# A change to a kernel

A Trainium2 kernel in Tile. Each change is traced through the code before it is run; then its result is given, and at the end why.

## The inputs

From the reference program:

~~~python
D_MODEL = 1024
BATCH = 1
SEQ = 1024
DEPTH = 1
N_META = 16
HEAD_DIM = 64
MIX_WIDTH = D_MODEL
W_A = MIX_WIDTH // 2
W_B = MIX_WIDTH - W_A
N_HEADS_A = W_A // HEAD_DIM
N_HEADS_B = W_B // HEAD_DIM
CONV_A_WIDTH = 3
CONV_B_WIDTH = 31
IN_PROJ_WIDTH = 3 * W_A + 2 * W_B
D_FF = ((8 * D_MODEL // 3 + 255) // 256) * 256
RMS_EPS = 1e-6
LN_EPS = 1e-5
kernel_name = "hybrid_shortconv_conformer_block"
_drawn_inputs = setup_inputs
def setup_inputs(seed: int = 0) -> dict:
    key = jax.random.key(seed)
    ks = jax.random.split(key, 20)
    f32 = jnp.float32
    def nrm(k, shape, scale):
        return jax.random.normal(k, shape, f32) * scale
    def gain(k, n):
        return jnp.ones((DEPTH, n), f32) + 0.05 * jax.random.normal(k, (DEPTH, n), f32)
    return {
        "x": jax.random.normal(ks[0], (BATCH, SEQ, D_MODEL), f32),
        "meta_tokens": nrm(ks[1], (N_META, D_MODEL), 1.0),
        "pre_mix_norm": gain(ks[2], D_MODEL),
        "w_in": nrm(ks[3], (DEPTH, D_MODEL, IN_PROJ_WIDTH), D_MODEL ** -0.5),
        "conv_a_w": nrm(ks[4], (DEPTH, CONV_A_WIDTH, W_A), CONV_A_WIDTH ** -0.5),
        "conv_b_w": nrm(ks[5], (DEPTH, CONV_B_WIDTH, W_B), CONV_B_WIDTH ** -0.5),
        "conv_b_bias": nrm(ks[6], (DEPTH, W_B), 0.02),
        "ln_b_gain": gain(ks[7], W_B),
        "ln_b_bias": nrm(ks[8], (DEPTH, W_B), 0.02),
        "w_out": nrm(ks[9], (DEPTH, MIX_WIDTH, D_MODEL), MIX_WIDTH ** -0.5),
        "post_mix_norm": gain(ks[10], D_MODEL),
        "pre_ffn_norm": gain(ks[11], D_MODEL),
        "w_gate": nrm(ks[12], (DEPTH, D_MODEL, D_FF), D_MODEL ** -0.5),
        "w_up": nrm(ks[13], (DEPTH, D_MODEL, D_FF), D_MODEL ** -0.5),
        "w_down": nrm(ks[14], (DEPTH, D_FF, D_MODEL), D_FF ** -0.5),
        "post_ffn_norm": gain(ks[15], D_MODEL),
    }
def setup_inputs(seed=0):
    import zlib
    import numpy as np
    out = dict(_drawn_inputs(seed))
    spreads = {}
    factors = {'conv_b_bias': 3.372, 'ln_b_bias': 6.503}
    for name, (base, spread) in spreads.items():
        noise = np.random.default_rng([zlib.crc32(name.encode()), seed]).standard_normal(out[name].shape)
        drawn = base * np.exp(spread * noise) if base else spread * noise
        out[name] = __import__('jax').numpy.asarray(drawn.astype(out[name].dtype))
    for name, factor in factors.items():
        out[name] = (out[name] * factor).astype(out[name].dtype)
    return out
~~~

## The kernel

This version passes the check below.

~~~python
from contextlib import ExitStack
import concourse.bass as bass
import concourse.tile as tile
from concourse import mybir
from concourse.masks import make_identity
from concourse._compat import with_exitstack
F32 = mybir.dt.float32
F32R = mybir.dt.float32r
I32 = mybir.dt.int32
AF = mybir.ActivationFunctionType
ALU = mybir.AluOpType
PSUM = bass.MemoryType.PSUM
P = 128
D = 1024
SEQ = 1024
META = 16
PAD = 4
TT = PAD + META + SEQ
T3 = TT // 3
CA = 3
CB = 31
TC = SEQ + CA - 1
C3 = TC // 3
G0 = CB - 1 - META - PAD
DFF = 2816
KD = D // P
NF = DFF // P
NP = NF // 2
HALF = SEQ // 2
RMS_EPS = 1e-6
LN_EPS = 1e-5
MAGIC = 1597463007.0
RSCALE = -1.0 / 8192.0
LOW = 2000
HEAD = (1, 6, 7, 7)
O_MIX = 0
O_CA = O_MIX + KD
O_CB = O_CA + 4 * CA
O_CBB = O_CB + 4 * CB
O_LG = O_CBB + 4
O_LB = O_LG + 4
NPAR = O_LB + 4
@with_exitstack
def hybrid_block(ctx: ExitStack, tc: tile.TileContext, xT, x, w_in, w_out, w_gate, w_up, w_down, par, g_post, g_ffn, g_out, out):
    nc = tc.nc
    const = ctx.enter_context(tc.tile_pool(name="const", bufs=1))
    dram = ctx.enter_context(tc.tile_pool(name="dram", bufs=1, space=bass.MemoryType.DRAM))
    wp = ctx.enter_context(tc.tile_pool(name="wp", bufs=3))
    xg = ctx.enter_context(tc.tile_pool(name="xg", bufs=8))
    sm = ctx.enter_context(tc.tile_pool(name="sm", bufs=2))
    tp = ctx.enter_context(tc.tile_pool(name="tp", bufs=5))
    pa = ExitStack()
    aux = pa.enter_context(tc.tile_pool(name="aux", bufs=2, space=PSUM))
    ident = const.tile([P, P], F32, name="ident")
    make_identity(nc, ident)
    pw = aux.tile([P, 512], F32, tag="a", name="warm")
    for i in range(12):
        nc.tensor.matmul(pw[:, :P], ident, ident, start=True, stop=True)
    ones = const.tile([P, P], F32, name="ones")
    nc.vector.memset(ones, 1.0 / 512.0)
    pr = const.tile([P, NPAR], F32, name="pr")
    def big(name, dt=F32R, pool=None):
        return (pool or xg).tile([P, 2 * TT if pool is None else 4 * HALF], dt, tag="x", name=name)
    def blocks(t):
        return t[:, : 4 * HALF].rearrange("p (a b) -> p a b", a=4)
    def load_unit(src, name):
        ws = wp.tile([P, D], F32, tag="ws", name=f"ws_{name}", bufs=3)
        nc.sync.dma_start(ws, src)
        return ws
    def split_unit(ws, name, eng=None):
        wh = wp.tile([P, D], F32R, tag="wh", name=f"wh_{name}")
        wl = wp.tile([P, D], F32R, tag="wl", name=f"wl_{name}")
        nc.scalar.copy(wh, ws)
        (eng or nc.gpsimd).tensor_tensor(wl, ws, wh.bitcast(F32), op=ALU.subtract)
        return wh, wl
    def unit(src, name, eng=None):
        return split_unit(load_unit(src, name), name, eng)
    def mm3(o, lh, ll, rh, rl, start, stop, again=False):
        nc.tensor.matmul(o, lh, rh, start=start, stop=False, skip_group_check=again)
        nc.tensor.matmul(o, lh, rl, start=False, stop=False, skip_group_check=again)
        nc.tensor.matmul(o, ll, rh, start=False, stop=stop, skip_group_check=again)
    def rsqrt_n(ss, inv_n, eps, n, name, more=None):
        v = sm.tile([P, 16], F32, tag="v", name=f"v_{name}")
        b = sm.tile([P, 16], I32, tag="b", name=f"b_{name}")
        s = sm.tile([P, 16], F32, tag="s", name=f"s_{name}")
        t = sm.tile([P, 16], F32, tag="tt", name=f"t_{name}")
        v, b, s, t = v[:, :n], b[:, :n], s[:, :n], t[:, :n]
        nc.vector.tensor_scalar(v, ss, inv_n, eps, op0=ALU.mult, op1=ALU.add)
        if more is not None:
            nc.vector.tensor_scalar(v, more, inv_n, v, op0=ALU.mult, op1=ALU.add)
        nc.vector.tensor_scalar(b, v.bitcast(I32), 1, None, op0=ALU.logical_shift_right)
        nc.vector.tensor_scalar(s.bitcast(I32), b, -1.0, MAGIC, op0=ALU.mult, op1=ALU.add)
        for k in (3.0, 12.0, 768.0):
            if n == 1:
                nc.vector.tensor_scalar(t, s, v, s, op0=ALU.mult, op1=ALU.mult)
            else:
                nc.vector.tensor_tensor(t, s, s, op=ALU.mult)
                nc.vector.tensor_tensor(t, t, v, op=ALU.mult)
            nc.vector.scalar_tensor_tensor(s, t, k, s, op0=ALU.subtract, op1=ALU.mult)
        return s
    p1 = ExitStack()
    ya = ExitStack()
    yap = ya.enter_context(tc.tile_pool(name="yap", bufs=8, side="right"))
    gp = p1.enter_context(tc.tile_pool(name="gp", bufs=4))
    ct = p1.enter_context(tc.tile_pool(name="ct", bufs=2))
    ps1 = p1.enter_context(tc.tile_pool(name="ps1", bufs=2, space=PSUM))
    def units_in(m):
        return w_in[m]
    M_B, M_C, M_H, M_V, M_G = 0, 4, 8, 12, 16
    nc.scalar.dma_start(pr, par)
    xhb = [big(f"xh{j}").rearrange("p (a b) -> p a b", a=2) for j in range(4)]
    xlb = [big(f"xl{j}").rearrange("p (a b) -> p a b", a=2) for j in range(4)]
    for t in xhb + xlb:
        nc.gpsimd.memset(t[:, :, :PAD].bitcast(F32), 0.0)
    xh = [xhb[k // 2][:, k % 2, :] for k in range(KD)]
    xl = [xlb[k // 2][:, k % 2, :] for k in range(KD)]
    def load_x(k):
        t = tp.tile([P, TT], F32, tag="t", name=f"xs{k}")[:, PAD:]
        nc.sync.dma_start(t, xT[k])
        return t
    w0 = {}
    for n in ("g0", "v0"):
        w0[n] = [wp.tile([P, D], dt, tag=tag, name=f"{tag}_in_{n}", bufs=3) for dt, tag in ((F32, "ws"), (F32R, "wh"), (F32R, "wl"))]
    def load_w0(n, m, c):
        nc.sync.dma_start(w0[n][0][:, c], units_in(m)[:, c])
    def split_w0(n, c):
        ws, wh, wl = w0[n]
        nc.scalar.copy(wh[:, c], ws[:, c])
        nc.vector.tensor_tensor(wl[:, c], ws[:, c], wh[:, c].bitcast(F32), op=ALU.subtract)
    sa = [gp.tile([P, G0 + TT], F32, tag="g", name=f"sa{j}")[:, G0 + PAD :] for j in range(2)]
    def split_x(k):
        h, l, t = xh[k][:, PAD:], xl[k][:, PAD:], xs[k]
        g = pr[:, O_MIX + k : O_MIX + k + 1]
        nc.scalar.activation(h, t, AF.Copy, scale=g)
        nc.vector.scalar_tensor_tensor(l, t, g, h.bitcast(F32), op0=ALU.mult, op1=ALU.subtract)
    def square_x(k):
        t = xs[k]
        if k < 2:
            nc.scalar.activation(sa[k], t, AF.Square)
        else:
            nc.scalar.activation(t, t, AF.Square)
            j = int(k in (3, 5))
            (nc.vector, nc.gpsimd)[j].tensor_tensor(sa[j], sa[j], t, op=ALU.add)
    xs = {}
    cut = [slice(0, 2 * P), slice(2 * P, D)]
    for j in range(2):
        load_w0("g0", M_G, cut[j])
        xs[j] = load_x(j)
        load_w0("v0", M_V, cut[j])
    for k in range(2, KD):
        xs[k] = load_x(k)
    for j in range(2):
        split_w0("g0", cut[j])
        split_x(j)
        split_w0("v0", cut[j])
    for k in range(KD):
        if k >= 2:
            split_x(k)
        square_x(k)
    wg0, wv0 = w0["g0"][1:], w0["v0"][1:]
    pg0 = ps1.tile([P, 3, 512], F32, tag="p", name="p_g0")
    pv0 = ps1.tile([P, 3, 512], F32, tag="p", name="p_v0")
    def mm_k(p, w, k, t0, n, parts):
        ks = slice(k * P, (k + 1) * P)
        for j in range(parts):
            ts_ = slice(t0 + j * n, t0 + (j + 1) * n)
            mm3(p[:, j, :n], w[0][:, ks], w[1][:, ks], xh[k][:, ts_], xl[k][:, ts_], k == 0, k == KD - 1)
    for k in range(KD):
        mm_k(pg0, wg0, k, 0, T3, 3)
        mm_k(pv0, wv0, k, 0, T3, 3)
    NT = SEQ // P
    ss = aux.tile([P, 512], F32, tag="a", name="ss_x")
    nc.vector.tensor_tensor(sa[0], sa[0], sa[1], op=ALU.add)
    for i in range(NT + 1):
        c = slice(META + i * P, META + (i + 1) * P) if i < NT else slice(0, META)
        nc.tensor.matmul(ss[: c.stop - c.start, i : i + 1], sa[0][:, c], ones[:, :1], start=True, stop=True)
    sx = sm.tile([P, 16], F32, tag="sx", name="sx")
    nc.gpsimd.memset(sx, 1.0)
    nc.vector.tensor_copy(sx[:, :NT], ss[:, :NT])
    nc.vector.tensor_copy(sx[:META, NT : NT + 1], ss[:META, NT : NT + 1])
    rx = rsqrt_n(sx[:, : NT + 1], 512.0 / D, RMS_EPS, NT + 1, "x")
    rB = gp.tile([P, TT], F32, tag="rB", name="rB", bufs=1)
    nc.gpsimd.memset(rB[:, :PAD], 0.0)
    for i0, i1 in ((NT, NT + 1), (0, 4), (4, 8)):
        pb = aux.tile([P, 512], F32, tag="a", name=f"pb_x{i0}")
        for i in range(i0, i1):
            n = P if i < NT else META
            nc.tensor.transpose(pb[:, (i - i0) * P : (i - i0) * P + n], rx[:n, i : i + 1].broadcast_to([n, P]), ident[:n, :n])
        n = META if i0 == NT else 512
        o = PAD if i0 == NT else PAD + META + i0 * P
        nc.scalar.activation(rB[:, o : o + n], pb[:, :n], AF.Copy, scale=RSCALE)
    r2 = gp.tile([P, TT], F32, tag="r2", name="r2", bufs=1)
    nc.gpsimd.tensor_tensor(r2, rB, rB, op=ALU.mult)
    rB3 = rB.rearrange("p (a b) -> p a b", a=3)
    gpad = []
    def glu(a, pgt, pvt, first):
        sg = tp.tile([P, TT], F32, tag="t", name=f"sg{a}")
        sg3 = sg.rearrange("p (a b) -> p a b", a=3)
        if first:
            nc.scalar.copy(sg3, pgt[:, :, :T3])
            vs = tp.tile([P, TT], F32, tag="t", name=f"vs{a}")
            nc.scalar.copy(vs.rearrange("p (a b) -> p a b", a=3), pvt()[:, :, :T3])
            nc.vector.tensor_tensor(sg, sg, rB, op=ALU.mult)
        else:
            nc.vector.tensor_tensor(sg3, pgt[:, :, :T3], rB3, op=ALU.mult)
        nc.scalar.activation(sg, sg, AF.Sigmoid)
        nc.gpsimd.tensor_tensor(sg, sg, rB, op=ALU.mult)
        gt = gp.tile([P, G0 + TT], F32, tag="g", name=f"g{a}")
        nc.gpsimd.memset(gt[:, :G0], 0.0)
        if first:
            nc.vector.tensor_tensor(gt[:, G0:], vs, sg, op=ALU.mult)
        else:
            nc.vector.tensor_tensor(gt[:, G0:].rearrange("p (a b) -> p a b", a=3), pvt()[:, :, :T3], sg3, op=ALU.mult)
        gpad.append(gt)
    z = [gp.tile([P, SEQ], F32, tag="z", name=f"z{a}") for a in range(4)]
    wb = lambda a, j: pr[:, O_CB + a * CB + j : O_CB + a * CB + j + 1]
    def conv_head(a):
        nc.scalar.activation(z[a], gpad[a][:, 0:SEQ], AF.Identity, scale=wb(a, 0), bias=pr[:, O_CBB + a : O_CBB + a + 1])
        for j in range(1, HEAD[a]):
            t = ct.tile([P, SEQ], F32, tag="ct", name=f"ct{a}{j}")
            nc.scalar.activation(t, gpad[a][:, j : j + SEQ], AF.Copy, scale=wb(a, j))
            nc.gpsimd.tensor_tensor(z[a], z[a], t, op=ALU.add)
    def conv_tail(pieces, psum=True):
        if psum:
            acc = [aux.tile([P, 512], F32, tag="a", name=f"acc{a}{hf}") for a, hf in pieces]
        else:
            acc = [z[a][:, hf * HALF : (hf + 1) * HALF] for a, hf in pieces]
        first = min(HEAD[a] for a, hf in pieces)
        for j in range(first, CB):
            for (a, hf), p in zip(pieces, acc):
                if j < HEAD[a]:
                    continue
                o = z[a][:, hf * HALF : (hf + 1) * HALF]
                s = gpad[a][:, hf * HALF + j : hf * HALF + j + HALF]
                nc.vector.scalar_tensor_tensor(o if j == CB - 1 else p, s, wb(a, j), o if j == HEAD[a] else p, op0=ALU.mult, op1=ALU.add)
    yh, yl = [None] * 8, [None] * 8
    yb = {}
    def chunk_sum(t, src):
        nc.vector.tensor_tensor(t, src(0), src(1), op=ALU.add)
        nc.vector.tensor_tensor(t, t, src(2), op=ALU.add)
        nc.vector.tensor_tensor(t, t, src(3), op=ALU.add)
        return t
    def spread(col, name):
        pb = aux.tile([P, 512], F32, tag="a", name=f"pb_{name}")
        for i in range(4):
            nc.tensor.transpose(pb[:, i * P : (i + 1) * P], col[:, i : i + 1].broadcast_to([P, P]), ident)
        return pb
    def layer_norm(hf):
        hs = slice(hf * HALF, (hf + 1) * HALF)
        zs = chunk_sum(ct.tile([P, SEQ], F32, tag="ct", name=f"zs{hf}")[:, :HALF], lambda a: z[a][:, hs])
        pm = aux.tile([P, 512], F32, tag="a", name=f"pm{hf}")
        nc.tensor.matmul(pm, ones, zs, start=True, stop=True)
        sq = [ct.tile([P, SEQ], F32, tag="ct", name=f"sq{hf}{i}") for i in range(2)]
        for a in range(4):
            nc.vector.tensor_tensor(z[a][:, hs], z[a][:, hs], pm, op=ALU.subtract)
            nc.scalar.activation(sq[a // 2][:, (a % 2) * HALF : (a % 2 + 1) * HALF], z[a][:, hs], AF.Square)
        vs = chunk_sum(sq[0][:, :HALF], lambda a: sq[a // 2][:, (a % 2) * HALF : (a % 2 + 1) * HALF])
        pst = aux.tile([P, 512], F32, tag="a", name=f"pst{hf}")
        for i in range(4):
            nc.tensor.matmul(pst[:, i : i + 1], vs[:, i * P : (i + 1) * P], ones[:, :1], start=True, stop=True)
        var = sm.tile([P, 16], F32, tag="var", name=f"var{hf}")
        nc.vector.tensor_copy(var[:, :4], pst[:, :4])
        r = rsqrt_n(var[:, :4], 1.0, LN_EPS, 4, f"ln{hf}")
        pv = spread(r, f"r{hf}")
        for a in range(4):
            if yh[4 + a] is None:
                if a % 2 == 0:
                    for j in "hl":
                        yb[j] = big(f"yb{j}{a}")[:, : 2 * SEQ].rearrange("p (a b) -> p a b", a=2)
                yh[4 + a] = yb["h"][:, a % 2, :]
                yl[4 + a] = yb["l"][:, a % 2, :]
            zz = z[a][:, hs]
            nc.vector.scalar_tensor_tensor(zz, zz, RSCALE, pv, op0=ALU.mult, op1=ALU.mult)
            nc.scalar.activation(zz, zz, AF.Silu, scale=pr[:, O_LG + a : O_LG + a + 1], bias=pr[:, O_LB + a : O_LB + a + 1])
            nc.scalar.copy(yh[4 + a][:, hs], zz)
            nc.vector.tensor_tensor(yl[4 + a][:, hs], zz, yh[4 + a][:, hs].bitcast(F32), op=ALU.subtract)
    def later():
        return tc.high_priority(offset=-LOW)
    glu(0, pg0, lambda: pv0, True)
    with later():
        conv_head(0)
    def proj(m, name, t0, n, parts):
        w = unit(units_in(m), name)
        p = ps1.tile([P, 3, 512], F32, tag="p", name=f"p_{name}")
        for k in range(KD):
            mm_k(p, w, k, t0, n, parts)
        return p
    def background(a):
        with later():
            conv_head(a)
            if a == 1:
                conv_tail([(0, 0), (0, 1)])
            elif a == 2:
                conv_tail([(1, 0), (2, 0)])
            elif a == 3:
                conv_tail([(3, 0), (1, 1)])
    for a in range(1, 4):
        pgt = proj(M_G + a, f"in_g{a}", 0, T3, 3)
        glu(a, pgt, lambda: proj(M_V + a, f"in_v{a}", 0, T3, 3), False)
        background(a)
    T0 = PAD + META
    rC = r2[:, T0 - CA + 1 :]
    rS = rB[:, T0:]
    for a in range(4):
        pc = proj(M_C + a, f"in_c{a}", T0 - CA + 1, C3, 3)
        cs = tp.tile([P, TT], F32, tag="t", name=f"cs{a}")[:, :TC]
        cs3 = cs.rearrange("p (a b) -> p a b", a=3)
        nc.scalar.copy(cs3, pc[:, :, :C3])
        nc.gpsimd.tensor_tensor(cs, cs, rC, op=ALU.mult)
        ph = proj(M_H + a, f"in_h{a}", T0 - CA + 1, C3, 3)
        nc.vector.tensor_tensor(cs3, ph[:, :, :C3], cs3, op=ALU.mult)
        wa = lambda j: pr[:, O_CA + a * CA + j : O_CA + a * CA + j + 1]
        cv = tp.tile([P, TT], F32, tag="t", name=f"cv{a}")[:, :SEQ]
        nc.scalar.activation(cv, cs[:, 0:SEQ], AF.Copy, scale=wa(0))
        for j in range(1, CA):
            u = tp.tile([P, TT], F32, tag="t", name=f"u{a}{j}")[:, :SEQ]
            nc.scalar.activation(u, cs[:, j : j + SEQ], AF.Copy, scale=wa(j))
            nc.gpsimd.tensor_tensor(cv, cv, u, op=ALU.add)
        nc.gpsimd.tensor_tensor(cv, cv, rS, op=ALU.mult)
        pb = proj(M_B + a, f"in_b{a}", T0, HALF, 2)
        cv2 = cv.rearrange("p (a b) -> p a b", a=2)
        nc.vector.tensor_tensor(cv2, pb[:, 0:2, :], cv2, op=ALU.mult)
        h = yap.tile([P, SEQ], F32R, tag="y", name=f"yh{a}")
        l = yap.tile([P, SEQ], F32R, tag="y", name=f"yl{a}")
        nc.scalar.copy(h, cv)
        nc.vector.tensor_tensor(l, cv, h.bitcast(F32), op=ALU.subtract)
        yh[a], yl[a] = h, l
        if a == 1:
            layer_norm(0)
            with later():
                conv_tail([(2, 1), (3, 1)], psum=False)
    gB = {}
    for name, src in (("post", g_post), ("ffn", g_ffn)):
        t = tp.tile([P, TT], F32, tag="t", name=f"gB_{name}")[:, :D]
        nc.scalar.dma_start(t, src.broadcast_to([P, D]))
        nc.scalar.mul(t, t, RSCALE)
        gB[name] = t
    layer_norm(1)
    p1.close()
    bp = ctx.enter_context(tc.tile_pool(name="bp", bufs=2))
    p2 = ExitStack()
    hp = p2.enter_context(tc.tile_pool(name="hp", bufs=4))
    ps2 = pa.enter_context(tc.tile_pool(name="ps2", bufs=6, space=PSUM))
    jp = ya.enter_context(tc.tile_pool(name="jp", bufs=2))
    hd = [dram.tile([P, D], F32, tag=f"hd{i}", name=f"hd{i}") for i in range(KD)]
    def leave_psum(i, p):
        jk = jp.tile([P, D], F32, tag="jk", name=f"jk{i}")
        s1 = sm.tile([P, 16], F32, tag="s1", name=f"s1_{i}", bufs=3)
        for q in range(2):
            d = slice(q * 512, (q + 1) * 512)
            sq = jp.tile([P, 512], F32, tag="sq", name=f"sq{i}{q}")
            nc.scalar.activation(sq, p[q], AF.Square, accum_out=s1[:, q : q + 1])
            nc.vector.tensor_tensor(jk[:, d], p[q], gB["post"][:, d], op=ALU.mult)
        return jk, s1
    def post_mix(i, jk, s1):
        h = hp.tile([P, D], F32, tag="h", name=f"h{i}")
        nc.sync.dma_start(h, x[i * P : (i + 1) * P, :])
        r1 = rsqrt_n(s1[:, 0:1], 1.0 / D, RMS_EPS, 1, f"pm{i}", s1[:, 1:2])
        nc.vector.scalar_tensor_tensor(h, jk, r1, h, op0=ALU.mult, op1=ALU.add)
        nc.sync.dma_start(hd[i], h)
        return h
    raw = {}
    def ffn_norm(i, h):
        n = tp.tile([P, TT], F32, tag="t", name=f"hn{i}")[:, :D]
        s2 = sm.tile([P, 16], F32, tag="s2", name=f"s2_{i}")
        nc.scalar.activation(n, h, AF.Square, accum_out=s2[:, 0:1])
        r2 = rsqrt_n(s2[:, 0:1], 1.0 / D, RMS_EPS, 1, f"pf{i}")
        nc.vector.scalar_tensor_tensor(n, h, r2, gB["ffn"], op0=ALU.mult, op1=ALU.mult)
        return n
    def turn(i, n):
        c = slice((i % 4) * P, (i % 4 + 1) * P)
        for q in range(2):
            pt = aux.tile([P, 512], F32, tag="a", name=f"pt{i}_{q}")
            for k in range(4):
                nc.tensor.transpose(pt[:, k * P : (k + 1) * P], n[:, (4 * q + k) * P : (4 * q + k + 1) * P], ident)
            p4 = pt.rearrange("p (a b) -> p a b", a=4)
            nc.scalar.copy(raw[q, i // 4][:, :, c], p4)
            if (q, i // 4) == (0, 0):
                nc.vector.tensor_copy(B11[0][:, :, c], p4)
                nc.vector.tensor_tensor(B11[1][:, :, c], p4, B11[0][:, :, c].bitcast(F32), op=ALU.subtract)
    B11 = [blocks(big(f"B11{j}", pool=bp)) for j in "hl"]
    for q, t in ((0, 0), (1, 1), (0, 1), (1, 0)):
        raw[q, t] = blocks(big(f"raw{q}{t}", F32))
    for grp in ((0, 1, 2), (3, 4, 5), (6, 7)):
        pm = {i: [ps2.tile([P, 512], F32, tag="p", name=f"po{i}{q}") for q in range(2)] for i in grp}
        for k in range(KD):
            w = unit(w_out[k], f"o{grp[0]}_{k}")
            for i in grp:
                c = slice(i * P, (i + 1) * P)
                for q in range(2):
                    d = slice(q * 512, (q + 1) * 512)
                    mm3(pm[i][q], yh[k][:, c], yl[k][:, c], w[0][:, d], w[1][:, d], k == 0, k == KD - 1)
        left = {i: leave_psum(i, pm[i]) for i in grp}
        if grp[-1] < KD - 1:
            for i in grp:
                turn(i, ffn_norm(i, post_mix(i, *left[i])))
    order_ = ExitStack()
    order_.enter_context(tc.manual_schedule())
    late = {i: post_mix(i, *left[i]) for i in grp}
    late = {i: ffn_norm(i, late[i]) for i in grp}
    ya.close()
    p2.close()
    rp = ctx.enter_context(tc.tile_pool(name="rp", bufs=5, side="right", reuse_waits="tile"))
    st = ctx.enter_context(tc.tile_pool(name="st", bufs=13, reuse_waits="tile"))
    psf = None
    def bank(name):
        return (psf or ps2).tile([P, 512], F32, tag="p", name=name)
    def piece(name):
        return st.tile([P, 512], F32, tag="s", name=name)
    def add(o, a, b, eng=None):
        (eng or nc.vector).tensor_tensor(o, a, b, op=ALU.add)
    def sub(o, a, b, eng=None):
        (eng or nc.vector).tensor_tensor(o, a, b, op=ALU.subtract)
    def mul(o, a, b, eng=None):
        (eng or nc.vector).tensor_tensor(o, a, b, op=ALU.mult)
    n_ops = [0]
    def operand(src, name):
        t = wp.tile([P, 2, 512], F32R, tag=("wh", "wl")[n_ops[0] % 2], name=f"op_{name}")
        n_ops[0] += 1
        nc.scalar.copy(t[:, 0, :], src)
        sub(t[:, 1, :], src, t[:, 0, :].bitcast(F32))
        return t
    def split_big(src, name, pools):
        o = [blocks(big(f"{name}{j}", pool=p)) for j, p in zip("hl", pools)]
        for h in range(2):
            s = slice(2 * h, 2 * h + 2)
            nc.scalar.copy(o[0][:, s, :], src[:, s, :])
            sub(o[1][:, s, :], src[:, s, :], o[0][:, s, :].bitcast(F32))
        return o
    def halves(f, o, a, b):
        for h in range(2):
            s = slice(2 * h, 2 * h + 2)
            f(o[:, s, :], a[:, s, :], b[:, s, :])
    names = ("A11", "A12", "A22", "S1", "S2", "S3", "S4")
    gd = {n: [dram.tile([P, 512], F32, tag=f"gd{n}_{j}", name=f"gd{n}_{j}") for j in range(NP)] for n in names}
    class Pair:
        def __init__(self, j):
            self.j, self.w, self.pb, self.v = j, [], {}, {}
            for m, src in enumerate((w_gate, w_up)):
                u = []
                for i in range(2):
                    if (m + i) % 2:
                        t = tp.tile([P, TT], F32, tag="t", name=f"u{j}{m}{i}")[:, :D]
                    else:
                        t = wp.tile([P, D], F32, tag="ws", name=f"u{j}{m}{i}")
                    nc.sync.dma_start(t, src[i * NP + j])
                    u.append(t)
                self.w.append((u[0][:, :512], u[0][:, 512:], u[1][:, :512], u[1][:, 512:]))
        def a_side(self, n, m):
            a11, a12, a21, a22 = self.w[m]
            if n == 1:
                s = a11
            elif n == 6:
                s1 = self.v["S1", m] = piece(f"S1{self.j}{m}")
                add(s1, a21, a22)
                sub(a21, a11, a21)
                sub(a11, s1, a11)
                s = a11
            elif n == 2:
                s = a12
            elif n == 5:
                s = self.v["S1", m]
            elif n == 7:
                s = a21
            elif n == 3:
                sub(a12, a12, a11)
                s = a12
            else:
                s = a22
            return operand(s, f"{n}_{self.j}{m}")
        def product(self, n, ops):
            where = {1: "x1", 2: "x1", 6: "y1", 5: "y2", 7: "x2", 4: "x2", 3: "y3"}[n]
            for m in range(2):
                if n not in (2, 4):
                    self.pb[where, m] = bank(f"{where}{self.j}{m}")
                p = self.pb[where, m]
                for k in range(4):
                    ks = slice(k * P, (k + 1) * P)
                    mm3(p, ops[m][:, 0, ks], ops[m][:, 1, ks], X[n][0][:, k, :], X[n][1][:, k, :], n not in (2, 4) and k == 0, k == 3, n in (2, 4))
            return lambda: [self.leave(n, m, self.pb[where, m]) for m in range(2)]
        def leave(self, n, m, p):
            v, j = self.v, self.j
            if n == 1:
                v["U2", m] = piece(f"U2{j}{m}")
                nc.scalar.copy(v["U2", m], p)
            elif n == 6:
                add(v["U2", m], p, v["U2", m])
            elif n == 2:
                if m == 0:
                    v["G11"] = piece(f"G11{j}")
                    nc.scalar.activation(v["G11"], p, AF.Silu)
                else:
                    mul(v["G11"], p, v["G11"])
                    self.store("A11", v["G11"])
            elif n == 5:
                v["U4", m] = piece(f"U4{j}{m}")
                add(v["U4", m], p, v["U2", m])
            elif n == 7:
                v["C22", m] = piece(f"C22{j}{m}")
                add(v["C22", m], p, v["U4", m])
                self.glu("C22", m)
            elif n == 3:
                add(v["U4", m], p, v["U4", m])
                self.glu("U4", m)
            else:
                add(v["U2", m], p, v["U2", m])
                self.glu("U2", m)
                if m == 1:
                    self.sums()
        def glu(self, c, m):
            v = self.v
            if m == 0:
                nc.scalar.activation(v[c, 0], v[c, 0], AF.Silu)
            else:
                mul(v[c, 0], v[c, 0], v[c, 1], nc.gpsimd)
        def store(self, name, t):
            nc.sync.dma_start(gd[name][self.j], t)
        def sums(self):
            v = self.v
            g11, g12, g21, g22 = v["G11"], v["U2", 0], v["U4", 0], v["C22", 0]
            self.store("A12", g12)
            self.store("A22", g22)
            s1 = piece(f"GS1{self.j}")
            add(s1, g21, g22, nc.gpsimd)
            self.store("S1", s1)
            sub(g21, g11, g21, nc.gpsimd)
            self.store("S3", g21)
            s2 = piece(f"GS2{self.j}")
            sub(s2, s1, g11, nc.gpsimd)
            self.store("S2", s2)
            s4 = piece(f"GS4{self.j}")
            sub(s4, g12, s2, nc.gpsimd)
            self.store("S4", s4)
    X = {1: B11}
    r11, r21, r12, r22 = raw[0, 0], raw[1, 0], raw[0, 1], raw[1, 1]
    def prepare():
        halves(sub, r11, r12, r11)
        X[5] = split_big(r11, "T1", (None, None))
        halves(sub, r11, r22, r11)
        X[6] = split_big(r11, "T2", (rp, rp))
        X[3] = split_big(r22, "B22", (rp, rp))
        halves(sub, r12, r22, r12)
        halves(sub, r21, r21, r11)
        X[7] = split_big(r12, "T3", (None, None))
        X[4] = split_big(r21, "T4", (None, rp))
    pairs = {0: Pair(0), 1: Pair(1)}
    order = [(j, n) for n in (1, 2) for j in range(2)] + [(j, n) for j in range(2) for n in (6, 5, 7, 3, 4)]
    order += [(j, n) for j in range(2, NP) for n in (1, 6, 2, 5, 7, 3, 4)]
    def a_side(s):
        if s >= len(order):
            return
        j, n = order[s]
        if n == 1 and 2 <= j + 1 < NP and j:
            pairs[j + 1] = Pair(j + 1)
        made[s] = [pairs[j].a_side(n, m) for m in range(2)]
    made = {}
    LEAD = 2
    last = None
    for s in range(LEAD):
        a_side(s)
    for s, (j, n) in enumerate(order):
        if s == 2:
            pa.close()
            psf = ctx.enter_context(tc.tile_pool(name="psf", bufs=8, space=PSUM, reuse_waits="tile"))
        done = pairs[j].product(n, made.pop(s))
        if s < 2:
            turn(6 + s, late[6 + s])
            if s == 0:
                X[2] = split_big(r21, "B21", (None, None))
            else:
                prepare()
        if last:
            last()
        a_side(s + LEAD)
        last = done
    gO = tp.tile([P, TT], F32, tag="t", name="gB_out")[:, :D]
    nc.scalar.dma_start(gO, g_out.broadcast_to([P, D]))
    nc.scalar.mul(gO, gO, RSCALE)
    hold = {n: blocks(big(n, F32, p)) for n, p in (("E1", rp), ("E5", rp), ("D11", None), ("D22", None))}
    E1, E5, D11, D22 = (hold[n] for n in ("E1", "E5", "D11", "D22"))
    QX = [bank(f"qx{i}") for i in range(4)]
    QY = [bank(f"qy{i}") for i in range(4)]
    ssq = [[sm.tile([P, 16], F32, tag="sp", name=f"sp{t}{dh}", bufs=4) for dh in range(2)] for t in range(2)]
    def squares(i, dh, src):
        jk = piece(f"jo{i}{dh}")
        nc.scalar.activation(jk, src, AF.Square, accum_out=ssq[i // 4][dh][:, i % 4 : i % 4 + 1])
    hr = {}
    def residual(ti):
        hr[ti] = tp.tile([P, TT], F32, tag="t", name=f"hr{ti}")[:, :D]
        nc.sync.dma_start(hr[ti], hd[ti])
    def scale(ti, r, parts, q):
        y, dq = parts[q], slice(q * 512, (q + 1) * 512)
        if q == 1:
            nc.scalar.activation(y, y, AF.Copy, scale=r)
            add(y, y, hr[ti][:, dq], nc.gpsimd)
        else:
            nc.vector.scalar_tensor_tensor(y, y, r, hr[ti][:, dq], op0=ALU.mult, op1=ALU.add)
        return lambda eng: eng.dma_start(out[ti * P : (ti + 1) * P, dq], y)
    work, made, loads = [], {}, {}
    def down(n, an, bside, banks, begin, leave):
        for j in range(NP - 2):
            work.append([n, j, an, bside, [(banks[i], i, j, begin and j == 0, False, not begin, None) for i in range(4)]])
        work.append([n, NP - 2, an, bside, []])
        work.append([n, NP - 1, an, bside, [(banks[i], i, j, False, j == NP - 1, not begin, leave) for i in range(4) for j in (NP - 2, NP - 1)]])
    def load(s):
        if s < len(work):
            n, j, an = work[s][:3]
            if s < 3:
                loads[s] = wp.tile([P, D], F32, tag="ws", name=f"a{n}_{j}")[:, :512]
            elif s < 6:
                loads[s] = tp.tile([P, TT], F32, tag="t", name=f"a{n}_{j}")[:, :512]
            else:
                loads[s] = piece(f"a{n}_{j}")
            nc.sync.dma_start(loads[s], gd[an][j])
    ready = {}
    def bsum(s):
        if s < len(work):
            ready[s] = work[s][3](work[s][1])
    def sides(s):
        bsum(s + 1)
        if s < len(work):
            n, j, an = work[s][:3]
            made[n, j] = operand(loads.pop(s), f"da{n}_{j}"), operand(ready.pop(s), f"db{n}_{j}")
    AHEAD = 6
    def run():
        bsum(0)
        for s in range(LEAD):
            sides(s)
        last()
        todo = []
        for s, (n, _, _, _, mms) in enumerate(work):
            for bank_, i, j, b, e, again, leave in mms:
                c = slice(i * P, (i + 1) * P)
                oa, ob = made[n, j]
                mm3(bank_, oa[:, 0, c], oa[:, 1, c], ob[:, 0, :], ob[:, 1, :], b, e, again)
                if e:
                    todo.append(lambda f=leave, i=i, b=bank_: f(i, b))
            load(s + AHEAD)
            sides(s + LEAD)
            if n == 3 and s % NP == 0:
                for ti in range(4):
                    residual(ti)
            if mms and not mms[-1][4]:
                for f in todo[:4]:
                    f()
                todo = todo[4:] + after
                after.clear()
        order_.close()
        for f in todo:
            f()
    after = []
    g0, g1 = gO[:, :512], gO[:, 512:]
    def in_place(f, o, a, b):
        def made(j):
            f(wd[j][o], wd[j][a], wd[j][b])
            return wd[j][o]
        return made
    def leave5(i, p):
        nc.scalar.copy(E5[:, i, :], p)
    def leave1(i, p):
        nc.scalar.copy(E1[:, i, :], p)
    def leave2(i, p):
        squares(i, 0, p)
        mul(D11[:, i, :], p, g0)
    def leave6(i, p):
        add(E1[:, i, :], p, E1[:, i, :])
        sub(E5[:, i, :], E1[:, i, :], E5[:, i, :], nc.gpsimd)
    def leave7(i, p):
        t = D22[:, i, :]
        add(t, p, E1[:, i, :])
        squares(4 + i, 1, t)
        mul(t, t, g1, nc.gpsimd)
    def finish3():
        tot = sm.tile([P, 16], F32, tag="tot", name="tot0")
        add(tot[:, :4], ssq[0][0][:, :4], ssq[0][1][:, :4])
        r = rsqrt_n(tot[:, :4], 1.0 / D, RMS_EPS, 4, "out0")
        def one(ti):
            parts = (D11[:, ti, :], E1[:, ti, :])
            st_ = [scale(ti, r[:, ti : ti + 1], parts, q) for q in range(2)]
            after.append(lambda: [f(nc.sync) for f in st_] + [residual(4 + ti)])
        return [lambda ti=ti: one(ti) for ti in range(4)]
    def leave3(i, p):
        t = E1[:, i, :]
        add(t, p, t)
        squares(i, 1, t)
        mul(t, t, g1, nc.gpsimd)
        if i == 3:
            after.append(lambda: after.extend(finish3()))
    def leave4(i, p):
        t = E5[:, i, :]
        add(t, p, t)
        squares(4 + i, 0, t)
        mul(t, t, g0, nc.gpsimd if i < 2 else nc.vector)
        a, b = (ssq[1][dh][:, i : i + 1] for dh in range(2))
        r = rsqrt_n(a, 1.0 / D, RMS_EPS, 1, f"out{4 + i}", b)
        for q in range(2):
            scale(4 + i, r, (t, D22[:, i, :]), q)(nc.sync)
    down(1, "A11", lambda j: wd[j][0], QX, True, leave1)
    down(5, "S1", in_place(sub, 0, 1, 0), QY, True, leave5)
    down(2, "A12", lambda j: wd[j][2], QX, False, leave2)
    down(6, "S2", in_place(sub, 0, 3, 0), QY, False, leave6)
    down(7, "S3", in_place(sub, 1, 3, 1), QX, True, leave7)
    down(3, "S4", lambda j: wd[j][3], QY, True, leave3)
    down(4, "A22", in_place(sub, 2, 2, 0), QX, False, leave4)
    wd = []
    for j in range(NP):
        t = big(f"wd{j}", F32, {0: bp, 1: bp, 2: rp, 3: rp, 10: rp}.get(j))[:, : 2 * D].rearrange("p (a b) -> p a b", a=4)
        nc.sync.dma_start(t, w_down[j].rearrange("p a (b c) -> p (a b) c", b=2))
        wd.append([t[:, i, :] for i in range(4)])
        if j in (1, 3, 5):
            load(j - 1)
            load(j)
    run()
_OUT = (1, SEQ, D)
def kernel(**inputs):
    import numpy as np
    import concourse.bacc as bacc
    from concourse.bass_utils import run_bass_kernel_spmd
    a = {k: np.asarray(v) for k, v in inputs.items()}
    def cols(v, n):
        v = v.reshape(-1, n, P)
        return np.transpose(v, (2, 1, 0)).reshape(P, -1)
    x = a["x"][0]
    tokens = np.concatenate([a["meta_tokens"], x], axis=0)
    par = np.concatenate(
        [
            cols(a["pre_mix_norm"], KD),
            cols(a["conv_a_w"][0], 4),
            cols(a["conv_b_w"][0], 4),
            cols(a["conv_b_bias"], 4),
            cols(a["ln_b_gain"], 4),
            cols(a["ln_b_bias"], 4),
        ],
        axis=1,
    )
    def units(w, n):
        return w.reshape(KD, P, n, P).transpose(2, 1, 0, 3).reshape(n, P, D)
    arrays = {
        "xT": np.ascontiguousarray(tokens.T).reshape(KD, P, META + SEQ),
        "x_tok": x,
        "w_in_u": units(a["w_in"][0], 20),
        "w_out_u": a["w_out"][0].reshape(KD, P, D),
        "w_gate_u": units(a["w_gate"][0], NF),
        "w_up_u": units(a["w_up"][0], NF),
        "w_down_u": a["w_down"][0].reshape(2, NP, P, D).transpose(1, 2, 0, 3),
        "par": par,
        "g_post": a["post_mix_norm"],
        "g_ffn": a["pre_ffn_norm"],
        "g_out": a["post_ffn_norm"],
    }
    arrays = {k: np.ascontiguousarray(v) for k, v in arrays.items()}
    nc = bacc.Bacc("TRN2", target_bir_lowering=False, num_devices=1)
    args = [nc.dram_tensor(k, v.shape, mybir.dt.from_np(v.dtype), kind="ExternalInput").ap() for k, v in arrays.items()]
    args.append(nc.dram_tensor("out", (SEQ, D), F32, kind="ExternalOutput").ap())
    with tile.TileContext(nc, schedule_with_timeline_sim=True) as tc:
        hybrid_block(tc, *args)
    r = run_bass_kernel_spmd(nc, [arrays], core_ids=[0])
    return r.results[0]["out"].reshape(_OUT)
~~~

## The check

Each version is built for the chip and then run in the instruction-level simulator with its race detector on. The run must end, and the outputs must be finite and agree with the reference within bounds. A version can fail by a data race, a semaphore race, a deadlock, NaN or inf, wrong values, a read of memory that it has not written, or a refusal by the build. The simulator fills memory that was never written with NaN and refuses most reads of bytes that still belong to an earlier tile. Tile gives a tile its slot at its first write; tiles of one tag take their slots in the order in which the code first writes them, while other ready work may be reordered; a deadlock over slots is found when the kernel is built.

## Change 1, to the kernel above

~~~diff
--- before.py
+++ after.py
@@ -367,6 +367,26 @@
         r2 = rsqrt_n(s2[:, 0:1], 1.0 / D, RMS_EPS, 1, f"pf{i}")
         nc.vector.scalar_tensor_tensor(n, h, r2, gB["ffn"], op0=ALU.mult, op1=ALU.mult)
         return n
+    def residual_x(i):
+        h = hp.tile([P, D], F32, tag="h", name=f"h{i}")
+        nc.sync.dma_start(h, x[i * P : (i + 1) * P, :])
+        return h
+    def norm_two(grp, left, hs):
+        v = sm.tile([P, 16], F32, tag="s2", name="late1")
+        for q, i in enumerate(grp):
+            nc.vector.tensor_tensor(v[:, q : q + 1], left[i][1][:, 0:1], left[i][1][:, 1:2], op=ALU.add)
+        r = rsqrt_n(v[:, :2], 1.0 / D, RMS_EPS, 2, "pml")
+        v2 = sm.tile([P, 16], F32, tag="s2", name="late2")
+        n = {}
+        for q, i in enumerate(grp):
+            nc.vector.scalar_tensor_tensor(hs[i], left[i][0], r[:, q : q + 1], hs[i], op0=ALU.mult, op1=ALU.add)
+            n[i] = tp.tile([P, TT], F32, tag="t", name=f"hn{i}")[:, :D]
+            nc.scalar.activation(n[i], hs[i], AF.Square, accum_out=v2[:, q : q + 1])
+            nc.sync.dma_start(hd[i], hs[i])
+        r = rsqrt_n(v2[:, :2], 1.0 / D, RMS_EPS, 2, "pfl")
+        for q, i in enumerate(grp):
+            nc.vector.scalar_tensor_tensor(n[i], hs[i], r[:, q : q + 1], gB["ffn"], op0=ALU.mult, op1=ALU.mult)
+        return n
     def turn(i, n):
         c = slice((i % 4) * P, (i % 4 + 1) * P)
         for q in range(2):
@@ -394,15 +414,7 @@
         if grp[-1] < KD - 1:
             for i in grp:
                 turn(i, ffn_norm(i, post_mix(i, *left[i])))
-    order_ = ExitStack()
-    order_.enter_context(tc.manual_schedule())
-    late = {i: post_mix(i, *left[i]) for i in grp}
-    late = {i: ffn_norm(i, late[i]) for i in grp}
-    ya.close()
-    p2.close()
-    rp = ctx.enter_context(tc.tile_pool(name="rp", bufs=5, side="right", reuse_waits="tile"))
-    st = ctx.enter_context(tc.tile_pool(name="st", bufs=13, reuse_waits="tile"))
-    psf = None
+    st = psf = None
     def bank(name):
         return (psf or ps2).tile([P, 512], F32, tag="p", name=name)
     def piece(name):
@@ -435,19 +447,23 @@
     gd = {n: [dram.tile([P, 512], F32, tag=f"gd{n}_{j}", name=f"gd{n}_{j}") for j in range(NP)] for n in names}
     class Pair:
         def __init__(self, j):
-            self.j, self.w, self.pb, self.v = j, [], {}, {}
+            self.j, self.u, self.pb, self.v = j, {}, {}, {}
+            if j >= 2:
+                for i in range(2):
+                    self.load(i)
+        def load(self, i):
+            j = self.j
             for m, src in enumerate((w_gate, w_up)):
-                u = []
-                for i in range(2):
-                    if (m + i) % 2:
-                        t = tp.tile([P, TT], F32, tag="t", name=f"u{j}{m}{i}")[:, :D]
-                    else:
-                        t = wp.tile([P, D], F32, tag="ws", name=f"u{j}{m}{i}")
-                    nc.sync.dma_start(t, src[i * NP + j])
-                    u.append(t)
-                self.w.append((u[0][:, :512], u[0][:, 512:], u[1][:, :512], u[1][:, 512:]))
+                if (m + i + (j < 2)) % 2 or (i, j) == (1, 1):
+                    t = tp.tile([P, TT], F32, tag="t", name=f"u{j}{m}{i}")[:, :D]
+                else:
+                    t = wp.tile([P, D], F32, tag="ws", name=f"u{j}{m}{i}")
+                nc.sync.dma_start(t, src[i * NP + j])
+                self.u[m, i] = t
         def a_side(self, n, m):
-            a11, a12, a21, a22 = self.w[m]
+            a11, a12 = self.u[m, 0][:, :512], self.u[m, 0][:, 512:]
+            if n not in (1, 2):
+                a21, a22 = self.u[m, 1][:, :512], self.u[m, 1][:, 512:]
             if n == 1:
                 s = a11
             elif n == 6:
@@ -533,44 +549,93 @@
             self.store("S4", s4)
     X = {1: B11}
     r11, r21, r12, r22 = raw[0, 0], raw[1, 0], raw[0, 1], raw[1, 1]
-    def prepare():
-        halves(sub, r11, r12, r11)
-        X[5] = split_big(r11, "T1", (None, None))
-        halves(sub, r11, r22, r11)
-        X[6] = split_big(r11, "T2", (rp, rp))
-        X[3] = split_big(r22, "B22", (rp, rp))
-        halves(sub, r12, r22, r12)
-        halves(sub, r21, r21, r11)
-        X[7] = split_big(r12, "T3", (None, None))
-        X[4] = split_big(r21, "T4", (None, rp))
-    pairs = {0: Pair(0), 1: Pair(1)}
+    def tsums(i):
+        c = slice(i * P, (i + 1) * P)
+        sub(r11[:, :, c], r12[:, :, c], r11[:, :, c])
+        sub(T2r[:, :, c], r22[:, :, c], r11[:, :, c])
+    def split_lo(o, src):
+        for h in range(2):
+            s = slice(2 * h, 2 * h + 2)
+            sub(o[1][:, s, :], src[:, s, :], o[0][:, s, :].bitcast(F32))
+    def pair(name, pools):
+        return [blocks(big(f"{name}{j}", pool=p)) for j, p in zip("hl", pools)]
+    def copy_hi(o, src):
+        for h in range(2):
+            s = slice(2 * h, 2 * h + 2)
+            nc.scalar.copy(o[0][:, s, :], src[:, s, :])
     order = [(j, n) for n in (1, 2) for j in range(2)] + [(j, n) for j in range(2) for n in (6, 5, 7, 3, 4)]
     order += [(j, n) for j in range(2, NP) for n in (1, 6, 2, 5, 7, 3, 4)]
+    pairs = {}
     def a_side(s):
         if s >= len(order):
             return
         j, n = order[s]
-        if n == 1 and 2 <= j + 1 < NP and j:
+        if j + 1 < NP and (n == 1 and j >= 2 or n == 6 and j == 1):
             pairs[j + 1] = Pair(j + 1)
         made[s] = [pairs[j].a_side(n, m) for m in range(2)]
     made = {}
     LEAD = 2
+    order_ = ExitStack()
+    order_.enter_context(tc.manual_schedule())
+    late_h = {i: residual_x(i) for i in grp}
+    pairs = {0: Pair(0), 1: Pair(1)}
+    pairs[0].load(0)
+    pairs[1].load(0)
+    pairs[0].load(1)
+    a_side(0)
+    late = norm_two(grp, left, late_h)
+    del late_h, left
+    ya.close()
+    p2.close()
+    rp = ctx.enter_context(tc.tile_pool(name="rp", bufs=5, side="right", reuse_waits="tile"))
+    st = ctx.enter_context(tc.tile_pool(name="st", bufs=13, reuse_waits="tile"))
+    psf = None
+    X[2] = pair("B21", (None, None))
+    copy_hi(X[2], r21)
+    for h in range(2):
+        sub(X[2][1][:, 2 * h : 2 * h + 2, :], r21[:, 2 * h : 2 * h + 2, :], X[2][0][:, 2 * h : 2 * h + 2, :].bitcast(F32), nc.gpsimd)
+    T2r = blocks(big("T2r", F32))
+    a_side(1)
+    tsums(0)
+    tsums(1)
     last = None
-    for s in range(LEAD):
-        a_side(s)
+    def t2():
+        X[6] = pair("T2", (rp, rp))
+        copy_hi(X[6], T2r)
+        split_lo(X[6], T2r)
+    def t1():
+        X[5] = pair("T1", (None, rp))
+        copy_hi(X[5], r11)
+        split_lo(X[5], r11)
+    def t3():
+        halves(sub, r12, r22, r12)
+        X[7] = pair("T3", (rp, rp))
+        copy_hi(X[7], r12)
+        split_lo(X[7], r12)
+    def b22():
+        X[3] = pair("B22", (None, None))
+        copy_hi(X[3], r22)
+        split_lo(X[3], r22)
+    def t4():
+        halves(sub, r21, r21, T2r)
+        X[4] = pair("T4", (None, None))
+        copy_hi(X[4], r21)
+        split_lo(X[4], r21)
+    extra = {1: t2, 2: t1, 3: t3, 4: b22, 5: t4}
     for s, (j, n) in enumerate(order):
         if s == 2:
             pa.close()
             psf = ctx.enter_context(tc.tile_pool(name="psf", bufs=8, space=PSUM, reuse_waits="tile"))
         done = pairs[j].product(n, made.pop(s))
         if s < 2:
-            turn(6 + s, late[6 + s])
-            if s == 0:
-                X[2] = split_big(r21, "B21", (None, None))
-            else:
-                prepare()
+            turn(6 + s, late.pop(6 + s))
+            tsums(2 + s)
         if last:
             last()
+        if s == 2:
+            pairs[1].load(1)
+        if s in extra:
+            extra[s]()
         a_side(s + LEAD)
         last = done
     gO = tp.tile([P, TT], F32, tag="t", name="gB_out")[:, :D]
@@ -588,20 +653,21 @@
     def residual(ti):
         hr[ti] = tp.tile([P, TT], F32, tag="t", name=f"hr{ti}")[:, :D]
         nc.sync.dma_start(hr[ti], hd[ti])
-    def scale(ti, r, parts, q):
+    def scale(ti, r, parts, q, both=False):
         y, dq = parts[q], slice(q * 512, (q + 1) * 512)
-        if q == 1:
+        if q == 1 and not both:
             nc.scalar.activation(y, y, AF.Copy, scale=r)
             add(y, y, hr[ti][:, dq], nc.gpsimd)
         else:
             nc.vector.scalar_tensor_tensor(y, y, r, hr[ti][:, dq], op0=ALU.mult, op1=ALU.add)
         return lambda eng: eng.dma_start(out[ti * P : (ti + 1) * P, dq], y)
     work, made, loads = [], {}, {}
-    def down(n, an, bside, banks, begin, leave):
-        for j in range(NP - 2):
+    def down(n, an, bside, banks, begin, leave, held=2):
+        for j in range(NP - held):
             work.append([n, j, an, bside, [(banks[i], i, j, begin and j == 0, False, not begin, None) for i in range(4)]])
-        work.append([n, NP - 2, an, bside, []])
-        work.append([n, NP - 1, an, bside, [(banks[i], i, j, False, j == NP - 1, not begin, leave) for i in range(4) for j in (NP - 2, NP - 1)]])
+        for j in range(NP - held, NP - 1):
+            work.append([n, j, an, bside, []])
+        work.append([n, NP - 1, an, bside, [(banks[i], i, j, False, j == NP - 1, not begin, leave) for i in range(4) for j in range(NP - held, NP)]])
     def load(s):
         if s < len(work):
             n, j, an = work[s][:3]
@@ -641,9 +707,9 @@
                 for ti in range(4):
                     residual(ti)
             if mms and not mms[-1][4]:
-                for f in todo[:4]:
+                for f in todo[:2]:
                     f()
-                todo = todo[4:] + after
+                todo = todo[2:] + after
                 after.clear()
         order_.close()
         for f in todo:
@@ -690,18 +756,18 @@
         t = E5[:, i, :]
         add(t, p, t)
         squares(4 + i, 0, t)
-        mul(t, t, g0, nc.gpsimd if i < 2 else nc.vector)
+        mul(t, t, g0, nc.gpsimd)
         a, b = (ssq[1][dh][:, i : i + 1] for dh in range(2))
         r = rsqrt_n(a, 1.0 / D, RMS_EPS, 1, f"out{4 + i}", b)
         for q in range(2):
-            scale(4 + i, r, (t, D22[:, i, :]), q)(nc.sync)
+            scale(4 + i, r, (t, D22[:, i, :]), q, i == 3)(nc.sync)
     down(1, "A11", lambda j: wd[j][0], QX, True, leave1)
     down(5, "S1", in_place(sub, 0, 1, 0), QY, True, leave5)
     down(2, "A12", lambda j: wd[j][2], QX, False, leave2)
     down(6, "S2", in_place(sub, 0, 3, 0), QY, False, leave6)
     down(7, "S3", in_place(sub, 1, 3, 1), QX, True, leave7)
     down(3, "S4", lambda j: wd[j][3], QY, True, leave3)
-    down(4, "A22", in_place(sub, 2, 2, 0), QX, False, leave4)
+    down(4, "A22", in_place(lambda o, a, b: sub(o, a, b, nc.gpsimd), 2, 2, 0), QX, False, leave4, 3)
     wd = []
     for j in range(NP):
         t = big(f"wd{j}", F32, {0: bp, 1: bp, 2: rp, 3: rp, 10: rp}.get(j))[:, : 2 * D].rearrange("p (a b) -> p a b", a=4)
~~~

### Trace

1. The hunks in order.
 - `residual_x` and `norm_two` are new: `hp` tag "h", `sm` tag "s2", `tp` tag "t" (`hn6`, `hn7`), `hd[6]`, `hd[7]`.
 - The start of manual scheduling, the closing of `ya`/`p2` and the opening of `rp`/`st` move down.
 - `Pair` splits its loads into `load(i)`, with a new choice between tp "t" and wp "ws".
 - `prepare` is replaced by `tsums`, `T2r` and `t2`, `t1`, `t3`, `b22`, `t4`: tag "x" in `xg` (8) and `rp` (5).
 - The prologue now runs `residual_x`, three `load` calls, `a_side(0)`, `norm_two`, then the pools, `X[2]`, `T2r`, `a_side(1)`, `tsums`.
 - In the loop, `turn` pops `late`; `pairs[1].load(1)` and the extras run after `last()`.
 - `scale` gets `both`, `down` gets `held`, `todo` drains by two, and some work moves to GpSimd.

2. `norm_two` arithmetic. `nc.vector.tensor_tensor(v[:, q : q + 1], left[i][1][:, 0:1], left[i][1][:, 1:2], op=ALU.add)` adds both halves of the square sum, which the old path folded in through `more`. `rsqrt_n(v[:, :2], ..., 2, "pml")` takes the `n != 1` branch, with SBUF operands on VectorE throughout. `v2` columns 0 and 1 come from the two `accum_out` writes before `rsqrt_n(v2[:, :2], ...)`. `late1` and `late2` take the two "s2" slots. The result has the same sign and scale as before, since `gB` carries `RSCALE`. The values close as correct.

3. `residual_x` uses `hp`, still open until `p2.close()`. Tag "h" has 4 slots; h6 and h7 reuse those of older h tiles whose readers precede them. `left` tiles live in `jp`/`sm`, and `ya.close()` follows their last read. `del late_h, left` removes names not used afterwards.

4. Which tag does each early load take? The test is `(m + i + (j < 2)) % 2 or (i, j) == (1, 1)`.
 - `pairs[0].load(0)`: m=0 gives 1, tp (u000); m=1 gives 2, ws (u010).
 - `pairs[1].load(0)`: m=0 tp (u100); m=1 ws (u110).
 - `pairs[0].load(1)`: m=0 gives 2, ws (u001); m=1 gives 3, tp (u011).
 So ws takes 3 of its 3 slots once the last w_out units are done, and tp takes 3.

5. Who else holds tp slots at that moment? `tp` is opened with `bufs=5` and every tile in it has tag "t". `gB["post"]` and `gB["ffn"]` are both made by `tp.tile([P, TT], F32, tag="t", name=f"gB_{name}")`. `gB["post"]` has its last read in `leave_psum` of tokens 6 and 7, before the prologue, so it is released. hn0 to hn5 are released once the transposes of `turn` have read them. `gB["ffn"]` is not released: the last loop of `norm_two` reads it in `nc.vector.scalar_tensor_tensor(n[i], hs[i], r[:, q : q + 1], gB["ffn"], ...)`.

6. First writes of tag "t" in code order from there, with slots in use.
 - Start: gB_ffn, 1.
 - u000: 2. u100: 3. u011: 4.
 - `a_side(0)` uses `operand`, which is wh/wl only: still 4.
 - hn6, first written by `nc.scalar.activation(n[i], hs[i], AF.Square, ...)` with q=0: 5.
 - hn7, same line with q=1: a sixth tile for five slots.
 Can one of the five holders be released without hn7?

7. Each holder in turn.
 - gB_ffn: its last reader is the multiply that writes `n[7]`; that comes after hn7's Square.
 - hn6: its last readers are the transposes in `turn(6, ...)`. They need the multiply on `n[6]`, which needs `r` from `v2[:, :2]`, whose column 1 is hn7's `accum_out`.
 - u000: `a11`/`a12` of pair 0, m=0. After `a_side(0)` it is still read by n=2 (`s = a12`), n=6 and n=3 (`sub(a12, a12, a11)`). Those operands start with `nc.scalar.copy` on ScalarE, after hn7's Square in program order.
 - u100: the same for pair 1; its first read is in `a_side(1)`, later still.
 - u011: `a21`/`a22` of pair 0, m=1; read from n=6 on, and by n=7 and n=4.
 All five releases lie behind hn7's first write.

8. Could reordering break the cycle? `order_.enter_context(tc.manual_schedule())` is entered before the first of these loads, and tiles of one tag are first written in code order. u011's DMA is ahead of hn6 and hn7, so it cannot give up its slot to hn7. Inside `manual_schedule` ScalarE issues its instructions in the order written, so later copies cannot pass the blocked Square. Even without that, gB_ffn and hn6 need hn7 through data, and the three u tiles need their later readers in n=6, n=3 and n=4. Pair 0's n=6 product needs `X[6]`, built from `T2r` and `r11`, whose last columns need `turn(6)` and `turn(7)`, hence hn7.

9. Did the earlier order have the same excess? Its late `post_mix` and `ffn_norm` ran before `pairs = {0: Pair(0), 1: Pair(1)}`, so hn6 and hn7 were written with only gB_ffn beside them (3 of 5). A later weight load could then wait for `turn(6)` to release hn6, which PE reaches after product 0. The counts agree with a build that completes; the move of three tp loads ahead of `norm_two` is the difference.

10. Remaining places: tag "x". xg holds raw (4), then X2 (2), T2r and X5h in the four yb slots. rp holds X6 (2), X5l and X7 (2), which is 5. X3 takes the r11 and r12 slots after `t1` and `t3`; X4 takes r22 after `b22` and T2r after the subtraction in `t4`. At the end six wd tiles and D11, D22 fill 8 in xg; wd2, wd3, wd10, E1 and E5 fill 5 in rp. This closes.

11. Algebra: `tsums` gives r11 = B12-B11 (T1) and T2r = B22-T1; `t3` gives B22-B12 and `t4` gives B21-T2, as in `prepare`. `tsums(0)` and `tsums(1)` read token columns 0 to 255 of r12 and r22, tokens 4 and 5, already turned; `tsums(2 + s)` follows `turn(6 + s)`. Closed.

12. `held=3` for n=4: operands of j=8, 9 and 10 are alive together, three tiles each in wh and wl, against `bufs=3`; nothing is made after them. The new GpSimd `sub` and `mul` calls use SBUF operands only. Closed.

13. Weighing: tag "t" needs six live tiles (gB_ffn, u000, u100, u011, hn6, hn7) with five slots, and every release depends on the sixth write. This holds on every schedule that keeps code order within a tag, and nothing else found competes. The forecast is a slot deadlock, met when the kernel is built.

Verdict before the run: it deadlocks (chance of passing: 4 in 100).

### Result

The version deadlocked.

~~~text
DeadlockException: Deadlock detected!
Tile hn7_3276 (needed by I-3277, InstActivation from kernel.py::384) is waiting for a slot of tag 't' of pool 'tp' (bufs=5); all of that tag's slots are held by gB_ffn_2157, hn6_3272, u000_3233, u011_3243, u100_3237.
If the tiles on a line above must be live at the same time, raise bufs= for their tag or give some of them another tag.
  line 821, in kernel: with tile.TileContext(nc, schedule_with_timeline_sim=True) as tc:
~~~

## Trying a fix

Trace steps 6 to 8 found this fault. Tile `hn7` waits for tag 't' of pool 'tp' (bufs=5), held by gB_ffn, hn6, u000, u011 and u100. The early `pairs[0].load(1)` adds u011, which n=6 reads first; the repair moves that load behind `norm_two`.

~~~diff
--- before.py
+++ after.py
@@ -582,7 +582,7 @@
     pairs[0].load(0)
     pairs[1].load(0)
-    pairs[0].load(1)
     a_side(0)
     late = norm_two(grp, left, late_h)
+    pairs[0].load(1)
     del late_h, left
     ya.close()
~~~

hn7 now takes the fifth slot beside gB_ffn, u000, u100 and hn6. The last multiply of `norm_two` frees gB_ffn for u011, and the two turns free hn6 and hn7 for u101 and u111. Pair 2 finds the slots of pair 0 released, and "ws" still holds three tiles. The load still precedes `a_side(4)`, its first reader. The remaining risk is a fault in the rearranged "x" tiles or the drain of `todo`, which the build has not yet reached. Chance of passing: 87 in 100.

The patched version passed the check.

The run confirms that the build completes and the outputs agree once `pairs[0].load(1)` follows `norm_two`; the patched version was not run on a chip. The patch cures the fault for the check. It gives up issuing the loads of u001 and u011 ahead of `norm_two`; the two `load(0)` calls and `a_side(0)` stay ahead. By count hn7 takes the fifth of five slots, so tag "t" has none to spare there.

## Why change 1 failed

The deciding rule is that a tile takes a slot at its first write, which comes from the check's description. That description does not say when the slot is given back; Tile releases a tile only after all of its accesses. Before the change, the late norms ran ahead of every `Pair` load, so hn7 was only the third tile of its tag held at once. The slot count comes from the code and the message.

On a chip. The build stops while the instructions are being ordered, so no program exists and nothing reaches a chip.

The trace in hindsight. Step 6 decided it, counting hn7 as "a sixth tile for five slots", and step 7 showed for each holder why no release could come first. Both hold. Step 8 leaned partly on `manual_schedule`, whose body is not printed, but its data-dependence argument for gB_ffn and hn6 stands without it. The points of steps 10 to 12 (tag "x", the T sums, `held=3`) concern lines that the patched version keeps unaltered, and that version passed the check.

To carry over. When loads are moved ahead of a computation in a Tile kernel, count the live tiles per tag at each new first write, and check whether any holder can be released without that write. Here two tiles joined by one shared `rsqrt_n` had to be live together.
